# A change to a kernel

A Trainium2 kernel in Tile. Each change is traced through the code before it is run; then its result is given, and at the end why.

## The inputs

From the reference program:

~~~python
D_MODEL = 1024
BATCH = 1
SEQ = 256
DEPTH = 4
N_MIXERS = 3
MOBA_HEADS = 8
MOBA_HEAD_DIM = D_MODEL // MOBA_HEADS
MOBA_BLOCK = 256
MOBA_TOPK = 3
MOBA_Q_BLOCK = 64
SCONV_WIDTH = 3
GDN_HEADS = 8
GDN_HEAD_DIM = D_MODEL // GDN_HEADS
GDN_CONV_WIDTH = 4
GDN_CHUNK = 64
FFN_DIM = 2816
FFN_CONV_WIDTH = 3
NORM_EPS = 1e-6
NEG_INF = -1e30
N_MOBA = (DEPTH + 2) // 3
N_SCONV = (DEPTH + 1) // 3
N_GDN = DEPTH // 3
kernel_name = 'hybrid_moba_shortconv_gdn_convffn'
_drawn_inputs = setup_inputs
def setup_inputs(seed: int = 0) -> dict:
    key = jax.random.key(seed)
    ks = jax.random.split(key, 24)
    f32 = jnp.float32
    d = D_MODEL
    def dense(k, shape):
        return jax.random.normal(k, shape, f32) * (shape[-2] ** -0.5)
    def gain(k, shape):
        return 1.0 + 0.02 * jax.random.normal(k, shape, f32)
    def conv(k, shape):
        return jax.random.normal(k, shape, f32) * (shape[-2] ** -0.5)
    dt = jnp.exp(jax.random.uniform(ks[14], (N_GDN, GDN_HEADS), f32, math.log(1e-3), math.log(1e-1)))
    return {
        'x': jax.random.normal(ks[0], (BATCH, SEQ, d), f32),
        'mix_norm': gain(ks[1], (DEPTH, d)),
        'ffn_norm': gain(ks[2], (DEPTH, d)),
        'final_norm': gain(ks[3], (d,)),
        'moba_w_qkv': dense(ks[4], (N_MOBA, d, 3 * d)),
        'moba_w_o': dense(ks[5], (N_MOBA, d, d)),
        'sconv_w_in': dense(ks[6], (N_SCONV, d, 3 * d)),
        'sconv_conv': conv(ks[7], (N_SCONV, SCONV_WIDTH, d)),
        'sconv_w_out': dense(ks[8], (N_SCONV, d, d)),
        'gdn_w_in': dense(ks[9], (N_GDN, d, 4 * d + 2 * GDN_HEADS)),
        'gdn_conv': conv(ks[10], (N_GDN, GDN_CONV_WIDTH, 3 * d)),
        'gdn_a_log': jnp.log(jax.random.uniform(ks[11], (N_GDN, GDN_HEADS), f32, 1.0, 16.0)),
        'gdn_dt_bias': dt + jnp.log(-jnp.expm1(-dt)),
        'gdn_norm': gain(ks[12], (N_GDN, GDN_HEAD_DIM)),
        'gdn_w_o': dense(ks[13], (N_GDN, d, d)),
        'ffn_w_up': dense(ks[15], (DEPTH, d, 2 * FFN_DIM)),
        'ffn_conv': conv(ks[16], (DEPTH, FFN_CONV_WIDTH, 2 * FFN_DIM)),
        'ffn_w_down': dense(ks[17], (DEPTH, FFN_DIM, d)),
    }
def setup_inputs(seed=0):
    import zlib
    import numpy as np
    out = dict(_drawn_inputs(seed))
    spreads = {}
    factors = {}
    for name, (base, spread) in spreads.items():
        noise = np.random.default_rng([zlib.crc32(name.encode()), seed]).standard_normal(out[name].shape)
        drawn = base * np.exp(spread * noise) if base else spread * noise
        out[name] = jnp.asarray(drawn.astype(out[name].dtype))
    for name, factor in factors.items():
        out[name] = (out[name] * factor).astype(out[name].dtype)
    return out
~~~

## The kernel

This version passes the check below.

~~~python
from contextlib import ExitStack
import numpy as np
import concourse.bass as bass
import concourse.tile as tile
from concourse import mybir
from concourse._compat import with_exitstack
F32 = mybir.dt.float32
F32R = mybir.dt.float32r
AF = mybir.ActivationFunctionType
ALU = mybir.AluOpType
PSUM = bass.MemoryType.PSUM
P = 128
D = 1024
T = 256
DEPTH = 4
KB = D // P
H = 8
FFN = 2816
FB = FFN // P
EPS = 1e-6
CH = 8
CW = CH * P
N_MOBA, N_SCONV, N_GDN = 2, 1, 1
G_H = 4
BLK = 16
NB = 10
GDN_FILL = "q0 q1 q2 q3 q4 q5 q6 q7 v0 v1 v2 v3 z0 z1 z2 z3"
TILE = 0.327
LAG = 2.0
LQ, LI1, LI2, LV, LO = 6.0, 7.0, 10.0, 6.0, 6.0
PV_MIX = 0
PV_FFN = PV_MIX + DEPTH * KB
PV_FIN = PV_FFN + DEPTH * KB
PV_SC = PV_FIN + KB
PV_GC = PV_SC + 3 * KB
PV_FC = PV_GC + 4 * 3 * KB
PV_GN = PV_FC + DEPTH * 3 * 2 * FB
PV_N = PV_GN + 1
C_ID = 0
C_ONE = C_ID + P
C_BASE = C_ONE + P
C_TRI = C_BASE + 3 * P
C_NEG = C_TRI + P
C_BD = C_NEG + P
C_LV = C_BD + P
C_ST = C_LV + P
C_N = C_ST + 2 * H
def constants():
    i = np.arange(P)
    c = np.zeros((P, C_N), np.float32)
    c[:, C_ID:C_ID + P] = np.eye(P)
    c[:, C_ONE:C_ONE + P] = 1.0
    dist0 = i[:, None] - i[None, :]
    dist1 = P + i[:, None] - np.arange(2 * P)[None, :]
    base = np.concatenate([dist0, dist1], 1).astype(np.float32)
    c[:, C_BASE:C_BASE + 3 * P] = np.where(base >= 0, base, 1e33)
    c[:, C_TRI:C_TRI + P] = i[:, None] <= i[None, :]
    c[:, C_NEG:C_NEG + P] = np.where(i[None, :] >= i[:, None], 0.0, -1e30)
    c[:, C_ST:C_ST + 2 * H] = i[:, None] % (2 * H) == np.arange(2 * H)[None, :]
    c[:, C_BD:C_BD + P] = i[:, None] // BLK == i[None, :] // BLK
    c[:, C_LV:C_LV + P] = (c[:, C_BD:C_BD + P] == 0) & (i[:, None] // BLK == i[None, :] // BLK + 1) \
        & (i[:, None] // BLK % 2 == 1)
    return c
class Stream:
    RAW, AHEAD, FINE = 4, 4, 2
    def __init__(self, nc, pool, dram, n):
        self.nc, self.pool, self.dram, self.n = nc, pool, dram, n
        self.raw, self.parts = {}, {}
        self.loaded = self.split = self.piece = 0
        self.at = 0
    def pieces(self, c):
        n = 2 if c < self.FINE else 1
        return [slice(i * CW // n, (i + 1) * CW // n) for i in range(n)]
    def load_piece(self):
        c = self.loaded
        if c < self.n:
            if self.piece == 0:
                self.raw[c] = self.pool.tile([P, CW], F32, name="wraw", bufs=self.RAW)
            s = self.pieces(c)[self.piece]
            self.nc.sync.dma_start(out=self.raw[c][:, s], in_=self.dram[c][:, s])
            self.piece += 1
            if self.piece == len(self.pieces(c)):
                self.loaded, self.piece = c + 1, 0
    def load(self):
        c = self.loaded
        while self.loaded == c and c < self.n:
            self.load_piece()
    def convert(self):
        c = self.split
        if c < self.n:
            while self.loaded <= c:
                self.load()
            raw = self.raw.pop(c)
            hi = self.pool.tile([P, CW], F32R, name="whi", bufs=self.AHEAD + 1)
            lo = self.pool.tile([P, CW], F32R, name="wlo", bufs=self.AHEAD + 1)
            for s in self.pieces(c):
                self.nc.scalar.copy(hi[:, s], raw[:, s])
                self.nc.vector.tensor_sub(lo[:, s], raw[:, s], hi[:, s].bitcast(F32))
            self.parts[c] = (hi, lo)
            self.split += 1
            self.load()
    def take(self, n=1):
        c, o = divmod(self.at, CH)
        if o == 0:
            self.parts.pop(c - 1, None)
            while self.split < min(self.n, c + self.AHEAD):
                self.convert()
        self.at += n
        hi, lo = self.parts[c]
        s = slice(o * P, (o + n) * P)
        return hi[:, s], lo[:, s]
class Weave:
    def __init__(self):
        self.t, self.done, self.steps = 0.0, {}, []
    def set(self, name, lag=0.0):
        self.done[name] = self.t + lag
    def add(self, step):
        self.steps.append([self.t, step])
    def due(self, at):
        return max((self.done.get(n, 1e9) for n in at), default=self.t) if isinstance(at, tuple) else at
    def pump(self):
        while True:
            step = next((s for s in self.steps if self.due(s[0]) <= self.t), None)
            if step is None:
                return
            try:
                cost, wait = next(step[1])
                self.t += cost
                step[0] = wait if isinstance(wait, tuple) else self.t + wait
            except StopIteration:
                self.steps.remove(step)
    def until(self, at):
        while self.due(at) > self.t:
            self.t = min([self.due(at)] + [self.due(s[0]) for s in self.steps])
            assert self.t < 1e9, (at, [s[0] for s in self.steps])
            self.pump()
    def run(self, fill):
        for f in fill:
            if isinstance(f, tuple):
                self.until(f)
            else:
                self.t += f
            self.pump()
        while self.steps:
            self.until(min(self.due(s[0]) for s in self.steps))
            self.pump()
@with_exitstack
def trunk(ctx: ExitStack, tc: tile.TileContext, xT, wstream, pvec, cst, wba, hv, out, stop=99):
    nc = tc.nc
    V, S, G = nc.vector, nc.scalar, nc.gpsimd
    keep = ctx.enter_context(tc.tile_pool(name="keep", bufs=1))
    wpool = ctx.enter_context(tc.tile_pool(name="wpool", bufs=1))
    psum = ctx.enter_context(tc.tile_pool(name="psum", bufs=1, space=PSUM))
    tmp = ctx.enter_context(tc.tile_pool(name="tmp", bufs=2))
    x = keep.tile([P, KB, T], F32, name="x")
    xht = keep.tile([P, KB, T], F32R, name="xh")
    xlt = keep.tile([P, KB, T], F32R, name="xl")
    xh, xl = [[z[:, k, :] for k in range(KB)] for z in (xht, xlt)]
    pv = keep.tile([P, PV_N], F32, name="pv")
    cs = keep.tile([P, C_N], F32, name="cs")
    half8 = keep.tile([P, 2, 8], F32, name="half8")
    V.memset(half8[:, 0], -0.5)
    V.memset(half8[:, 1], 0.5)
    warm = keep.tile([P, 8], F32, name="warm")
    S.activation(warm, half8[:, 0], AF.Square)
    ws = Stream(nc, wpool, wstream, wstream.shape[0])
    nc.sync.dma_start(out=pv[:, :PV_SC], in_=pvec[:, :PV_SC])
    for k in range(0, KB, 2):
        nc.sync.dma_start(out=x[:, k:k + 2], in_=xT[:, k:k + 2])
        ws.load_piece()
    nc.sync.dma_start(out=cs[:, :C_TRI], in_=cst[:, :C_TRI])
    ws.load()
    nc.sync.dma_start(out=pv[:, PV_SC:], in_=pvec[:, PV_SC:])
    ws.load()
    nc.sync.dma_start(out=cs[:, C_TRI:], in_=cst[:, C_TRI:])
    class Tensor:
        last = None
        def matmul(self, *a, **k):
            self.last = nc.tensor.matmul(*a, **k)
        def transpose(self, *a, **k):
            self.last = nc.tensor.transpose(*a, **k)
    PE = Tensor()
    def after(inst):
        tc.add_manual_dep(inst.ins, PE.last.ins.name, mybir.DependencyInfo(
            mybir.DependencyClass.NoSync, mybir.DependencyReason.SCHED_ONLY), reason="a DMA's latency")
    ident = cs[:, C_ID:C_ID + P]
    tri = cs[:, C_TRI:C_TRI + P]
    ones = cs[:, C_ONE:C_ONE + P]
    def bank(tag, bufs=4):
        return psum.tile([P, 512], F32, name=tag, bufs=bufs)
    def col(c):
        return pv[:, c:c + 1]
    sums = []
    def feed(n, gain, square=True):
        xn = x[:, n, :]
        if gain is not None:
            S.activation(xh[n], xn, AF.Copy, scale=col(gain + n))
            V.scalar_tensor_tensor(xl[n], xn, col(gain + n), xh[n].bitcast(F32),
                                   op0=ALU.mult, op1=ALU.subtract)
        if square:
            squares(n)
    def squares(n):
        if n == 0:
            sums.clear()
        sq = tmp.tile([P, T], F32, name="sq", bufs=5)
        S.activation(sq, x[:, n, :], AF.Square)
        if 0 < n < KB - 2:
            G.tensor_add(sums[0], sums[0], sq)
        else:
            sums.append(sq)
    wv = Weave()
    ctx.enter_context(tc.manual_schedule(engines={mybir.EngineType.PE}))
    class Norm:
        def steps(self):
            wv.done.pop("norm", None)
            if not sums:
                for n in range(KB):
                    squares(n)
            ps = bank("sm")
            for i, sq in enumerate(sums):
                for j in range(2):
                    PE.matmul(ps[:, j:j + 1], lhsT=sq[:, j * P:(j + 1) * P], rhs=ones[:, 0:1],
                              start=(i == 0 and j == 0), stop=(i == 2), skip_group_check=True)
            ms = tmp.tile([P, 2], F32, name="ms")
            V.tensor_scalar(ms, ps[:, 0:2], 1.0 / D, EPS, op0=ALU.mult, op1=ALU.add)
            self.rt = tmp.tile([P, 2], F32, name="rt")
            G.tensor_tensor(self.rt, ms, half8[:, 0, 0:2], op=ALU.pow)
            yield 0.3, 1.5 * LAG
            pb = bank("sm")
            for j in range(2):
                PE.matmul(pb[:, j * P:(j + 1) * P], lhsT=self.rt[:, j:j + 1].to_broadcast([P, P]), rhs=ident,
                          start=True, stop=True)
            self.rb = tmp.tile([P, T], F32, name="rb")
            S.copy(self.rb, pb[:, :T])
            self.rb2 = self.rb.unsqueeze(1).to_broadcast([P, 2, T])
            wv.set("norm")
            yield 0.45, 0
    def product(ps, n, rh, rl, ks=None):
        for k in range(n):
            wh, wl = ws.take()
            PE.matmul(ps, lhsT=wh, rhs=rh[k], start=(k == 0), stop=False, skip_group_check=True)
            PE.matmul(ps, lhsT=wh, rhs=rl[k], start=False, stop=False, skip_group_check=True)
            PE.matmul(ps, lhsT=wl, rhs=rh[k], start=False, stop=(k == n - 1), skip_group_check=True)
            yield TILE
    def product2(ps, ks, n, rh, rl):
        for k in ks:
            for g in range(2):
                wh, wl = ws.take()
                po = ps[:, g * T:(g + 1) * T]
                first, last = k == 0 and g == 0, k == n - 1
                PE.matmul(po, lhsT=wh, rhs=rh[k], start=first, stop=False, skip_group_check=True)
                PE.matmul(po, lhsT=wh, rhs=rl[k], start=False, stop=False, skip_group_check=True)
                PE.matmul(po, lhsT=wl, rhs=rh[k], start=False, stop=last, skip_group_check=True)
            yield 2 * TILE
    def pairs(z):
        return z.rearrange("p (g t) -> p g t", g=2)
    def residual(n_k, rh, rl, gain, parts=1, needs=None):
        pss = {}
        for i in range(parts):
            ks = range(i * n_k // parts, (i + 1) * n_k // parts)
            if needs:
                yield needs[i]
            for n in range(0, KB, 2):
                if i == 0:
                    pss[n] = bank("mm")
                yield from product2(pss[n], ks, n_k, rh, rl)
                if i == parts - 1:
                    xn = x[:, n:n + 2, :]
                    V.tensor_add(xn, xn, pairs(pss[n]))
                    feed(n, gain)
                    feed(n + 1, gain)
    def split(dst_h, dst_l, src):
        S.copy(dst_h, src)
        V.tensor_sub(dst_l, src, dst_h.bitcast(F32))
    def conv(y, u, taps):
        S.activation(y, u, AF.Copy, scale=col(taps[0]))
        for d, c in enumerate(taps[1:], 1):
            V.scalar_tensor_tensor(y[:, d:], u[:, :T - d], col(c), y[:, d:], op0=ALU.mult, op1=ALU.add)
    def ffn(l, gain):
        base = PV_FC + l * 3 * 2 * FB
        nm = Norm()
        with tc.tile_pool(name=f"ffn{l}", bufs=1) as pool:
            ah = pool.tile([P, FB, T], F32R, name="ah")
            al = pool.tile([P, FB, T], F32R, name="al")
            def gate(j, ps):
                yield 0, ("norm",)
                u = pool.tile([P, 2, T], F32, name="u", bufs=2)
                V.tensor_mul(u, pairs(ps), nm.rb2)
                y = pool.tile([P, 2, T], F32, name="y", bufs=2)
                for g in range(2):
                    conv(y[:, g, :], u[:, g, :],
                         [base + k * 2 * FB + g * FB + j for k in (2, 1, 0)])
                S.activation(y[:, 0, :], y[:, 0, :], AF.Silu)
                a = pool.tile([P, T], F32, name="a", bufs=2)
                V.tensor_mul(a, y[:, 0, :], y[:, 1, :])
                split(ah[:, j, :], al[:, j, :], a)
            def fill():
                for j in range(FB):
                    ps = bank("mm")
                    yield from product2(ps, range(KB), KB, xh, xl)
                    if j == 0:
                        wv.add(nm.steps())
                    wv.add(gate(j, ps))
                yield from residual(FB, [ah[:, j, :] for j in range(FB)], [al[:, j, :] for j in range(FB)], gain)
            wv.run(fill())
    def moba(gain):
        scale = P ** -0.5
        nm = Norm()
        with tc.tile_pool(name="moba", bufs=1) as pool:
            rq = pool.tile([P, 2, T], F32, name="rq")
            pT = pool.tile([P, H, 3, P], F32, name="pT")
            v = pool.tile([P, 2, D], F32, name="v")
            oh = pool.tile([P, H, T], F32R, name="oh")
            ol = pool.tile([P, H, T], F32R, name="ol")
            rows = (slice(0, P), slice(P, 3 * P))
            def head(h, ps):
                yield 0, ("norm",)
                if h == 0:
                    V.tensor_scalar(rq[:, 0, :], nm.rb, -scale, None, op0=ALU.mult)
                    V.tensor_copy(rq[:, 1, :], nm.rb)
                qk = pool.tile([P, 2, T], F32, name="qk", bufs=2)
                V.tensor_mul(qk, pairs(ps), rq)
                nb = pool.tile([P, 3 * P], F32, name="nb", bufs=2)
                S.mul(nb, cs[:, C_BASE:C_BASE + 3 * P], 2.0 ** -(h + 1))
                yield 0, LAG
                sc = bank("sm")
                PE.matmul(sc[:, :P], lhsT=qk[:, 0, :P], rhs=qk[:, 1, :P], start=True, stop=True)
                PE.matmul(sc[:, P:3 * P], lhsT=qk[:, 0, P:], rhs=qk[:, 1, :], start=True, stop=True)
                p = pool.tile([P, 3 * P], F32, name="p", bufs=2)
                st = pool.tile([P, 6], F32, name="st", bufs=2)
                for i, s in enumerate(rows):
                    V.tensor_tensor_reduce(out=p[:, s], in0=sc[:, s], in1=nb[:, s], scale=1.0, scalar=3e38,
                                           op0=ALU.add, op1=ALU.min, accum_out=st[:, i:i + 1])
                    S.activation(p[:, s], p[:, s], AF.Exp, bias=st[:, i:i + 1], scale=-1.0,
                                 accum_out=st[:, 2 + i:3 + i])
                V.reciprocal(st[:, 4:6], st[:, 2:4])
                for i, s in enumerate(rows):
                    V.tensor_scalar(p[:, s], p[:, s], st[:, 4 + i:5 + i], None, op0=ALU.mult)
                yield 0.65, 2.5 * LAG
                pt = bank("sm")
                for i in range(3):
                    PE.transpose(pt[:, i * P:(i + 1) * P], p[:, i * P:(i + 1) * P], ident)
                S.copy(pT[:, h].rearrange("p a b -> p (a b)"), pt[:, :3 * P])
                wv.set(f"p{h}", LAG)
                yield 0.16, 0
            def mix(half, pss):
                for t in range(2):
                    S.activation(v[:, t, half * 512:(half + 1) * 512], pss[t], AF.Copy, scale=nm.rt[:, t:t + 1])
                yield 0, LAG
                for h in range(4 * half, 4 * half + 4):
                    yield 0, (f"p{h}",)
                    po = bank("sm")
                    hs = slice(h * P, (h + 1) * P)
                    PE.matmul(po[:, :T], lhsT=v[:, 0, hs], rhs=pT[:, h, 0:2, :], start=True, stop=False)
                    PE.matmul(po[:, P:T], lhsT=v[:, 1, hs], rhs=pT[:, h, 2, :], start=False, stop=True)
                    split(oh[:, h, :], ol[:, h, :], po[:, :T])
                    yield 0.65, 0
                wv.set(f"o{half}", LAG)
            def fill():
                for n in list(wv.done):
                    if n != "norm":
                        wv.done.pop(n)
                for h in range(H):
                    ps = bank("mm")
                    yield from product2(ps, range(KB), KB, xh, xl)
                    if h == 0:
                        wv.add(nm.steps())
                    wv.add(head(h, ps))
                for half in range(2):
                    pss = [bank("mm") for _ in range(2)]
                    for k in range(KB):
                        wh, wl = ws.take(4)
                        for t in range(2):
                            th, tl = xh[k][:, t * P:(t + 1) * P], xl[k][:, t * P:(t + 1) * P]
                            PE.matmul(pss[t], lhsT=th, rhs=wh, start=(k == 0), stop=False)
                            PE.matmul(pss[t], lhsT=tl, rhs=wh, start=False, stop=False)
                            PE.matmul(pss[t], lhsT=th, rhs=wl, start=False, stop=(k == KB - 1))
                        yield 4 * TILE
                    wv.add(mix(half, pss))
                yield from residual(H, [oh[:, h, :] for h in range(H)], [ol[:, h, :] for h in range(H)], gain,
                                    parts=2, needs=[("o0",), ("o1",)])
            wv.run(fill())
    def sconv(gain):
        nm = Norm()
        with tc.tile_pool(name="sconv", bufs=1) as pool:
            r2 = pool.tile([P, T], F32, name="r2")
            yh = pool.tile([P, KB, T], F32R, name="yh")
            yl = pool.tile([P, KB, T], F32R, name="yl")
            def gate(j, pcx, pb):
                yield 0, ("norm",)
                if j == 0:
                    V.tensor_mul(r2, nm.rb, nm.rb)
                c = pool.tile([P, T], F32, name="c", bufs=2)
                V.tensor_mul(c, pcx[:, :T], r2)
                V.tensor_mul(c, c, pcx[:, T:])
                y = pool.tile([P, T], F32, name="y", bufs=2)
                conv(y, c, [PV_SC + k * KB + j for k in (2, 1, 0)])
                V.tensor_mul(y, y, nm.rb)
                V.tensor_mul(y, y, pb[:, :T])
                split(yh[:, j, :], yl[:, j, :], y)
            def fill():
                for j in range(KB):
                    pcx, pb = bank("mm"), bank("mm")
                    yield from product2(pcx, range(KB), KB, xh, xl)
                    if j == 0:
                        wv.add(nm.steps())
                    yield from product(pb[:, :T], KB, xh, xl)
                    wv.add(gate(j, pcx, pb))
                yield from residual(KB, [yh[:, j, :] for j in range(KB)], [yl[:, j, :] for j in range(KB)], gain)
            wv.run(fill())
    def gdn(gain):
        nm = Norm()
        NS = 2 * G_H
        with tc.tile_pool(name="gdn", bufs=1) as pool, \
                tc.tile_pool(name="gdn_dram", bufs=2, space=bass.MemoryType.DRAM) as dram:
            wb = pool.tile([P, KB, 2 * H], F32, name="wb")
            hp = pool.tile([P, 2 * H], F32, name="hp")
            nc.sync.dma_start(out=wb, in_=wba)
            nc.sync.dma_start(out=hp, in_=hv)
            ws2 = pool.tile([P, KB, 4 * H], F32R, name="ws2")
            S.copy(ws2[:, :, :2 * H], wb)
            V.tensor_sub(ws2[:, :, 2 * H:], wb, ws2[:, :, :2 * H].bitcast(F32))
            bt = pool.tile([P, 2, H], F32, name="bt")
            g = pool.tile([P, 2, H], F32, name="g")
            gc = pool.tile([P, 3, H], F32, name="gc")
            dl = pool.tile([P, H], F32, name="dl")
            eg = pool.tile([P, H], F32, name="eg")
            neg = pool.tile([P, H], F32, name="neg")
            yh, yl = {}, {}
            def big(dt=F32):
                return pool.tile([P, NS, P], dt, name="big", bufs=NB)
            def taps(q, h):
                return [PV_GC + k * 3 * KB + q * KB + h for k in (3, 2, 1, 0)]
            def gates():
                e = pool.tile([P, 2, H], F32, name="e")
                ea = pool.tile([P, H], F32, name="ea")
                pg = bank("sm")
                for k in range(KB):
                    PE.matmul(pg[:4 * H, :T], lhsT=ws2[:, k, :], rhs=xh[k], start=(k == 0), stop=False)
                    PE.matmul(pg[:4 * H, :T], lhsT=ws2[:, k, :], rhs=xl[k], start=False, stop=(k == KB - 1))
                yield 1.75, ("norm",)
                gs = pool.tile([4 * H, T], F32, name="gs")
                S.copy(gs, pg[:4 * H, :T])
                yield 0, LAG
                pba = bank("sm")
                for t in range(2):
                    PE.matmul(pba[:, t * 16:(t + 1) * 16], lhsT=gs[:, t * P:(t + 1) * P],
                              rhs=cs[:4 * H, C_ST:C_ST + 2 * H], start=True, stop=True)
                for t in range(2):
                    V.tensor_scalar(bt[:, t, :], pba[:, t * 16:t * 16 + H], nm.rt[:, t:t + 1], None, op0=ALU.mult)
                    V.scalar_tensor_tensor(g[:, t, :], pba[:, t * 16 + H:t * 16 + 16], nm.rt[:, t:t + 1], hp[:, H:],
                                           op0=ALU.mult, op1=ALU.add)
                yield 0.1, 0
                S.activation(bt, bt, AF.Exp, scale=-1.0)
                S.activation(e, g, AF.Abs)
                S.activation(e, e, AF.Exp, scale=-1.0)
                S.activation(ea, hp[:, :H], AF.Exp)
                S.activation(e, e, AF.Ln, bias=1.0)
                V.tensor_scalar(bt, bt, 1.0, None, op0=ALU.add)
                V.reciprocal(bt, bt)
                V.scalar_tensor_tensor(g, g, 0.0, e, op0=ALU.max, op1=ALU.add)
                V.scalar_tensor_tensor(g, g, -1.0, ea.unsqueeze(1).to_broadcast([P, 2, H]),
                                       op0=ALU.mult, op1=ALU.mult)
                yield 0, 5 * LAG
                pg = bank("sm")
                PE.matmul(pg[:, 0:2 * H], lhsT=tri, rhs=g.rearrange("p a b -> p (a b)"), start=True, stop=False,
                          skip_group_check=True)
                PE.matmul(pg[:, 2 * H:3 * H], lhsT=ones, rhs=g[:, 0, :], start=False, stop=True,
                          skip_group_check=True)
                V.tensor_copy(gc.rearrange("p a b -> p (a b)"), pg[:, :3 * H])
                V.tensor_sub(dl, gc[:, 2, :], gc[:, 0, :])
                S.activation(dl, dl, AF.Exp)
                S.activation(eg, gc[:, 1, :], AF.Exp)
                V.tensor_scalar(neg, eg, -1.0, None, op0=ALU.mult)
                wv.set("gates")
                yield 0.1, LAG
                for s in halves:
                    yield from decays(s)
            class Half:
                def __init__(self, h0):
                    self.h0, self.y = h0, []
            def decays(s):
                s.dt = big().rearrange("p (a t) i -> p a t i", t=2)
                for a2 in range(0, G_H, 2):
                    pd = bank("sm")
                    for q in range(4):
                        h, t = s.h0 + a2 + q // 2, q % 2
                        PE.matmul(pd[:, q * P:(q + 1) * P], lhsT=g[:, t, h:h + 1].to_broadcast([P, P]),
                                  rhs=tri, start=True, stop=True)
                    for q in range(4):
                        a, t = a2 + q // 2, q % 2
                        V.scalar_tensor_tensor(s.dt[:, a, t, :], pd[:, q * P:(q + 1) * P],
                                               gc[:, t, s.h0 + a:s.h0 + a + 1], cs[:, C_NEG:C_NEG + P],
                                               op0=ALU.subtract, op1=ALU.add)
                    yield 0.9, 0
                S.activation(s.dt, s.dt, AF.Exp)
                wv.set(f"d{s.h0}")
            def queries_keys(h, ps):
                yield 0, ("norm",)
                u = pool.tile([P, 2, T], F32, name="u", bufs=4)
                V.tensor_mul(u, pairs(ps), nm.rb2)
                y = pool.tile([P, 2, T], F32, name="yqk", bufs=H)
                for q in range(2):
                    conv(y[:, q, :], u[:, q, :], taps(q, h))
                yield 0, (f"d{G_H}",)
                S.activation(y, y, AF.Silu)
                halves[h // G_H].y.append(y)
                wv.set(f"q{h}", LQ)
            def lengths(s):
                s.kt = pool.tile([P, G_H, P], F32, name="kt", bufs=2)
                s.rn = pool.tile([P, 2, NS], F32, name="rn", bufs=2)
                sj = pool.tile([P, 2, NS], F32, name="sj", bufs=2)
                sw = pool.tile([P, G_H], F32, name="sw", bufs=2)
                sm = pool.tile([P, 2, NS], F32, name="sums", bufs=2)
                for a in range(G_H):
                    yield 0, (f"q{s.h0 + a}",)
                    pt = bank("sm")
                    for i in range(4):
                        q, t = divmod(i, 2)
                        PE.transpose(pt[:, i * P:(i + 1) * P], s.y[a][:, q, t * P:(t + 1) * P], ident)
                    S.copy(s.kt[:, a, :], pt[:, 2 * P:3 * P])
                    for i in range(4):
                        q, t = divmod(i, 2)
                        m = 2 * a + t
                        jk = pool.tile([P, P], F32, name="jk", bufs=1)
                        S.activation(jk, pt[:, i * P:(i + 1) * P], AF.Square, accum_out=sm[:, q, m:m + 1])
                    yield 0.22, 0
                yield 0, ("gates",)
                V.tensor_scalar(sj[:, 0, :], sm[:, 0, :], EPS, float(P), op0=ALU.add, op1=ALU.mult)
                V.tensor_scalar(sj[:, 1, :], sm[:, 1, :], EPS, None, op0=ALU.add)
                for q in (1, 0):
                    G.tensor_tensor(s.rn[:, q, :], sj[:, q, :], half8[:, q, :], op=ALU.pow)
                s.sk = pool.tile([P, NS], F32, name="sk", bufs=2)
                V.reciprocal(s.sk, sj[:, 1, :])
                sk = s.sk.rearrange("p (a t) -> p t a", t=2)
                V.tensor_mul(sk, sk, bt[:, :, s.h0:s.h0 + G_H])
                V.tensor_mul(sw, sk[:, 0, :], dl[:, s.h0:s.h0 + G_H])
                V.tensor_mul(s.kt, s.kt, sw.unsqueeze(2).to_broadcast([P, G_H, P]))
                wv.set(f"l{s.h0}")
            def systems(s):
                s.aq = pool.tile([P, NS, 2, P], F32, name="aq", bufs=2)
                yield 0, (f"d{s.h0}",)
                for a in range(G_H):
                    y = s.y[a]
                    pk = bank("sm")
                    for t in range(2):
                        ts = slice(t * P, (t + 1) * P)
                        PE.matmul(pk[:, t * T:(t + 1) * T], lhsT=y[:, 1, ts], rhs=y[:, 0:2, ts],
                                  start=True, stop=True)
                    for t in range(2):
                        m = 2 * a + t
                        V.scalar_tensor_tensor(s.aq[:, m], pk[:, t * T:(t + 1) * T].rearrange(
                            "p (q i) -> p q i", q=2), s.sk[:, m:m + 1],
                            s.dt[:, a, t, :].unsqueeze(1).to_broadcast([P, 2, P]), op0=ALU.mult, op1=ALU.mult)
                    yield 0.87, 0.5 * LAG
                nb = P // BLK
                row = (BLK * P + BLK) * nb
                d1 = dram.tile([NS * row], F32, name="d1")
                nc.sync.dma_start(
                    out=d1.rearrange("(m x) -> m x", m=NS)[:, :P * P].rearrange("m (p c) -> p m c", p=P),
                    in_=s.aq[:, :, 1, :])
                s.d1 = d1
            def invert(s):
                nb, d1 = P // BLK, s.d1
                bl = pool.tile([NS * nb, BLK, BLK], F32, name="bl", bufs=1)
                with nc.allow_non_contiguous_dma(reason="16 values of a block's row"):
                    nc.sync.dma_start(
                        out=bl, in_=d1.rearrange("(q y) -> q y", q=NS * nb)[:, :BLK * P]
                        .rearrange("q (j c) -> q j c", j=BLK)[:, :, :BLK])
                xb = pool.tile([NS * nb, BLK, BLK], F32, name="xb", bufs=1)
                xm = pool.tile([NS * nb, BLK, BLK], F32, name="xm", bufs=1)
                G.memset(xb, 0.0)
                G.memset(xb.rearrange("p j i -> p (j i)")[:, ::BLK + 1], 1.0)
                yield 0, LI1
                after(V.tensor_scalar(xb[:, 0, 1:], bl[:, 0, 1:], -1.0, None, op0=ALU.mult))
                for k in range(1, BLK - 1):
                    n, r = k + 1, BLK - 1 - k
                    V.tensor_mul(xm[:, :n, :r], xb[:, :n, k:k + 1].to_broadcast([NS * nb, n, r]),
                                 bl[:, k:k + 1, k + 1:].to_broadcast([NS * nb, n, r]))
                    V.tensor_sub(xb[:, :n, k + 1:], xb[:, :n, k + 1:], xm[:, :n, :r])
                d2 = dram.tile([NS, nb, BLK, BLK], F32, name="d2")
                nc.sync.dma_start(out=d2.rearrange("m b j i -> (m b) j i"), in_=xb)
                xc = pool.tile([P, NS, BLK], F32, name="xc", bufs=1)
                with nc.allow_non_contiguous_dma(reason="16 values of a block's row"):
                    nc.sync.dma_start(out=xc, in_=d2.rearrange("m b j i -> (b j) m i"))
                s.xt = big()
                yield 0, LI2
                after(V.tensor_mul(s.xt.rearrange("p m (b i) -> p m b i", b=nb),
                             xc.unsqueeze(2).to_broadcast([P, NS, nb, BLK]),
                             cs[:, C_BD:C_BD + P].rearrange("p (b i) -> p b i", b=nb).unsqueeze(1)
                             .to_broadcast([P, NS, nb, BLK])))
                yield 0, LAG
            def upright(s):
                for m0 in range(0, NS, 4):
                    px = bank("sm")
                    for m in range(4):
                        PE.transpose(px[:, m * P:(m + 1) * P], s.xt[:, m0 + m, :], ident)
                    S.copy(s.xi[:, m0:m0 + 4, :].rearrange("p m i -> p (m i)"), px)
                yield 0.44, LAG
            def join16(s):
                s.xi = big()
                yield from upright(s)
                pms = {}
                for m0 in range(0, NS, 4):
                    pp = bank("sm")
                    for m in range(4):
                        PE.matmul(pp[:, m * P:(m + 1) * P], lhsT=s.aq[:, m0 + m, 1, :], rhs=s.xi[:, m0 + m, :],
                                  start=True, stop=True)
                    pms[m0] = pool.tile([P, 4, P], F32, name="m4", bufs=6)
                    V.tensor_mul(pms[m0], pp.rearrange("p (m i) -> p m i", m=4),
                                 cs[:, C_LV:C_LV + P].unsqueeze(1).to_broadcast([P, 4, P]))
                    yield 0.87, LAG / 2
                for m0 in range(0, NS, 4):
                    xt = s.xt[:, m0:m0 + 4, :]
                    pzt = bank("sm")
                    for m in range(4):
                        PE.matmul(pzt[:, m * P:(m + 1) * P], lhsT=pms[m0][:, m, :], rhs=xt[:, m, :],
                                  start=True, stop=True)
                    V.tensor_sub(xt, xt, pzt.rearrange("p (m i) -> p m i", m=4))
                    yield 0.87, LAG / 2
                yield from upright(s)
            def join_half(s, n, starts, lower):
                pp, pzt = bank("sm"), bank("sm")
                cols = lambda z, m: z[:, m * n:(m + 1) * n]
                wide = lambda z: z.rearrange("p (m i) -> p m i", m=NS)
                for b in starts:
                    up, dn = slice(b, b + n), slice(b + n, b + 2 * n)
                    for m in range(NS):
                        PE.matmul(cols(pp[dn], m), lhsT=s.aq[up, m, 1, dn], rhs=s.xi[up, m, up],
                                  start=True, stop=True)
                pm = pool.tile([P, NS, n], F32, name="m4", bufs=6)
                for b in starts:
                    dn = slice(b + n, b + 2 * n)
                    S.mul(pm[dn], wide(pp[dn, :NS * n]), -1.0)
                yield 0.43 * len(starts) * n / 32, LAG
                for b in starts:
                    up, dn = slice(b, b + n), slice(b + n, b + 2 * n)
                    for m in range(NS):
                        PE.matmul(cols(pzt[up], m), lhsT=pm[dn, m, :], rhs=s.xt[dn, m, dn], start=True, stop=True)
                    S.copy(s.xt[up, :, dn], wide(pzt[up, :NS * n]))
                    if b in lower:
                        pz = bank("sm")
                        for m in range(NS):
                            PE.matmul(cols(pz[dn], m), lhsT=s.xt[dn, m, dn], rhs=pm[dn, m, :],
                                      start=True, stop=True)
                        S.copy(s.xi[dn, :, up], wide(pz[dn, :NS * n]))
                yield 0.43 * (len(starts) + len(lower)) * n / 32, LAG
            def values(h, ps):
                s, a = halves[h // G_H], h % G_H
                yield 0, ("norm",)
                if a == 0:
                    s.r = big().rearrange("p (t a) i -> p t a i", t=2)
                u = pool.tile([P, 2, T], F32, name="u", bufs=4)
                V.tensor_mul(u, pairs(ps), nm.rb2)
                y = pool.tile([P, 2, T], F32, name="u", bufs=4)
                for q in range(2):
                    conv(y[:, q, :], u[:, q, :], taps(2, h + q))
                S.activation(y, y, AF.Silu)
                yield 0, LV
                yield 0, (f"l{s.h0}",)
                pt = bank("sm")
                for i in range(4):
                    q, t = divmod(i, 2)
                    PE.transpose(pt[:, i * P:(i + 1) * P], y[:, q, t * P:(t + 1) * P], ident)
                for i in range(4):
                    q, t = divmod(i, 2)
                    m = 2 * (a + q) + t
                    S.activation(s.r[:, t, a + q, :], pt[:, i * P:(i + 1) * P], AF.Copy,
                                 scale=s.rn[:, 1, m:m + 1])
                wv.set(f"v{h}", LAG)
                yield 0.22, 0
            def solve(s, t):
                pw = bank("sm")
                for a in range(G_H):
                    PE.matmul(pw[:, a * P:(a + 1) * P], lhsT=s.xt[:, 2 * a + t, :], rhs=s.r[:, t, a, :],
                              start=True, stop=True)
                w = pool.tile([P, G_H, P], F32, name="m4", bufs=6)
                S.copy(w.rearrange("p a i -> p (a i)"), pw)
                return w
            def scores(s, t, w):
                po = bank("sm")
                for a in range(G_H):
                    PE.matmul(po[:, a * P:(a + 1) * P], lhsT=s.aq[:, 2 * a + t, 0, :], rhs=w[:, a, :],
                              start=True, stop=True)
                return po
            def finish(s, t, o):
                if t == 0:
                    s.og = big().rearrange("p (a t) i -> p a t i", t=2)
                jk = pool.tile([P, P], F32, name="jk", bufs=1)
                f = pool.tile([P, 2, G_H], F32, name="f", bufs=2)
                for a in range(G_H):
                    m = 2 * a + t
                    S.activation(jk, o[:, a, :], AF.Square, scale=s.rn[:, 0, m:m + 1],
                                 accum_out=f[:, 0, a:a + 1])
                V.tensor_scalar(f[:, 0, :], f[:, 0, :], 1.0 / P, EPS, op0=ALU.mult, op1=ALU.add)
                G.tensor_tensor(f[:, 1, :], f[:, 0, :], half8[:, 0, :G_H], op=ALU.pow)
                V.tensor_mul(f[:, 1, :], f[:, 1, :], s.rn[:, 0, :].rearrange("p (a t) -> p t a", t=2)[:, t, :])
                on = pool.tile([P, G_H, P], F32, name="m4", bufs=6)
                V.tensor_mul(on, o, f[:, 1, :].unsqueeze(2).to_broadcast([P, G_H, P]))
                yield 0, 2 * LAG
                pt = bank("sm")
                for a in range(G_H):
                    PE.transpose(pt[:, a * P:(a + 1) * P], on[:, a, :], ident)
                S.copy(s.og[:, :, t, :], pt.rearrange("p (a i) -> p a i", a=G_H))
                if t == 1:
                    wv.set(f"f{s.h0}")
                yield 0.22, 0
            def half(s):
                yield from lengths(s)
                yield from systems(s)
                yield from invert(s)
                yield from join16(s)
                yield from join_half(s, 32, (0, 64), (0,))
                yield from join_half(s, 64, (0,), ())
                yield 0, (f"v{s.h0}", f"v{s.h0 + 2}")
                w = solve(s, 0)
                yield 0.87, LAG
                pst = bank("sm")
                for a in range(G_H):
                    PE.matmul(pst[:, a * P:(a + 1) * P], lhsT=s.kt[:, a, :], rhs=w[:, a, :], start=True, stop=True)
                st = pool.tile([P, G_H, P], F32, name="m4", bufs=6)
                S.copy(st.rearrange("p a i -> p (a i)"), pst)
                po = scores(s, 0, w)
                yield 1.74, LAG / 2
                wv.add(finish(s, 0, po.rearrange("p (a i) -> p a i", a=G_H)))
                ps = bank("sm")
                for a in range(G_H):
                    PE.matmul(ps[:, a * P:(a + 1) * P], lhsT=s.y[a][:, 1, P:], rhs=st[:, a, :],
                              start=True, stop=True)
                for a in range(G_H):
                    h = s.h0 + a
                    V.scalar_tensor_tensor(s.r[:, 1, a, :], ps[:, a * P:(a + 1) * P], neg[:, h:h + 1],
                                           s.r[:, 1, a, :], op0=ALU.mult, op1=ALU.add)
                pq = bank("sm")
                for a in range(G_H):
                    PE.matmul(pq[:, a * P:(a + 1) * P], lhsT=s.y[a][:, 0, P:], rhs=st[:, a, :],
                              start=True, stop=True)
                qs = pool.tile([P, G_H, P], F32, name="m4", bufs=6)
                V.tensor_mul(qs, pq.rearrange("p (a i) -> p a i", a=G_H),
                             eg[:, s.h0:s.h0 + G_H].unsqueeze(2).to_broadcast([P, G_H, P]))
                yield 1.74, LAG
                w = solve(s, 1)
                yield 0.87, LAG
                po = scores(s, 1, w)
                V.tensor_add(qs, qs, po.rearrange("p (a i) -> p a i", a=G_H))
                yield 0.87, LAG
                yield from finish(s, 1, qs)
                for h in range(s.h0, s.h0 + G_H, 2):
                    yield 0, (f"z{h}", f"f{s.h0}")
                    output(h)
                wv.set(f"o{s.h0 // G_H}", LO)
            zs = {}
            def gate(h, ps):
                yield 0, ("norm",)
                z = zs[h] = pool.tile([P, 2, T], F32, name="z", bufs=4)
                V.tensor_mul(z, pairs(ps), nm.rb2)
                S.activation(z, z, AF.Silu)
                wv.set(f"z{h}")
            def output(h):
                n, a = divmod(h, G_H)
                if a == 0:
                    yh[n], yl[n] = [big(F32R).rearrange("p (a t) i -> p a (t i)", t=2) for _ in range(2)]
                    for b in range(G_H):
                        yhs[h + b], yls[h + b] = yh[n][:, b, :], yl[n][:, b, :]
                z = zs.pop(h)
                o2 = halves[n].og[:, a:a + 2].rearrange("p a t i -> p a (t i)")
                V.scalar_tensor_tensor(z, o2, col(PV_GN), z, op0=ALU.mult, op1=ALU.mult)
                split(yh[n][:, a:a + 2, :], yl[n][:, a:a + 2, :], z)
            halves = [Half(0), Half(G_H)]
            yhs, yls = {}, {}
            def fill():
                for n in list(wv.done):
                    if n != "norm":
                        wv.done.pop(n)
                for job in GDN_FILL.split():
                    n = int(job[1:])
                    ps = bank("mm")
                    yield from product2(ps, range(KB), KB, xh, xl)
                    if job == "q0":
                        wv.add(nm.steps())
                        wv.add(gates())
                        wv.add(half(halves[0]))
                        wv.add(half(halves[1]))
                    wv.add({"q": queries_keys, "v": values, "z": gate}[job[0]](n if job[0] == "q" else 2 * n, ps))
                yield from residual(KB, yhs, yls, gain, parts=2, needs=[("o0",), ("o1",)])
            wv.run(fill())
    for n in range(KB):
        feed(n, PV_MIX, square=False)
    subs = []
    for l in range(DEPTH):
        kind = l % 3
        subs.append((lambda g, l=l, kind=kind: moba(g) if kind == 0 else sconv(g) if kind == 1
                     else gdn(g), PV_FFN + l * KB))
        subs.append((lambda g, l=l: ffn(l, g), PV_MIX + (l + 1) * KB if l + 1 < DEPTH else None))
    for n, (f, g) in enumerate(subs):
        if n >= stop:
            break
        f(g)
    if stop < 99:
        nc.sync.dma_start(out=out, in_=x)
        return
    nm = Norm()
    wv.add(nm.steps())
    wv.run([])
    fin = ctx.enter_context(tc.tile_pool(name="fin", bufs=4))
    for n in range(KB):
        o = fin.tile([P, T], F32, name="o")
        V.scalar_tensor_tensor(o, x[:, n, :], col(PV_FIN + n), nm.rb, op0=ALU.mult, op1=ALU.mult)
        (nc.sync if n % 2 else nc.scalar).dma_start(out=out[:, n], in_=o)
def tiles(w, cols):
    k = w.shape[0] // P
    t = w.reshape(k, P, w.shape[1] // P, P).transpose(2, 0, 1, 3)
    return t[np.asarray(cols)].reshape(-1, P, P)
def turns(t, n, g):
    return t.reshape(-1, g, n, P, P).transpose(0, 2, 1, 3, 4)
def parted(t):
    return t.reshape(KB // 2, 2, KB // 2, 2, P, P).transpose(1, 0, 2, 3, 4, 5)
def pack(t):
    return t.reshape(-1, CH, P, P).transpose(0, 2, 1, 3).reshape(-1, P, CW)
def layout(a):
    a = {k: np.asarray(v) for k, v in a.items()}
    parts = []
    n_of = [0, 0, 0]
    for l in range(DEPTH):
        kind = l % 3
        j = n_of[kind]
        n_of[kind] += 1
        if kind == 0:
            w = a["moba_w_qkv"][j]
            parts.append(pack(turns(tiles(w, [c for h in range(H) for c in (h, H + h)]), KB, 2)))
            v = w[:, 2 * D:].reshape(KB, P, 2, 4, P).transpose(2, 0, 3, 1, 4).reshape(-1, P, P)
            parts.append(pack(v))
            parts.append(pack(parted(turns(tiles(a["moba_w_o"][j], range(KB)), KB, 2))))
        elif kind == 1:
            w = a["sconv_w_in"][j]
            cx = turns(tiles(w, [c for i in range(KB) for c in (KB + i, 2 * KB + i)]), KB, 2)
            b = tiles(w, range(KB)).reshape(KB, KB, P, P)
            parts.append(pack(np.concatenate([cx.reshape(KB, 2 * KB, P, P), b], 1)))
            parts.append(pack(turns(tiles(a["sconv_w_out"][j], range(KB)), KB, 2)))
        else:
            w = a["gdn_w_in"][j][:, :4 * D]
            cols = []
            for job in GDN_FILL.split():
                n = int(job[1:])
                cols += {"q": [n, H + n], "v": [2 * H + 2 * n, 2 * H + 2 * n + 1],
                         "z": [3 * H + 2 * n, 3 * H + 2 * n + 1]}[job[0]]
            parts.append(pack(turns(tiles(w, cols), KB, 2)))
            parts.append(pack(parted(turns(tiles(a["gdn_w_o"][j], range(KB)), KB, 2))))
        parts.append(pack(turns(tiles(a["ffn_w_up"][l], [c for i in range(FB) for c in (i, FB + i)]), KB, 2)))
        parts.append(pack(turns(tiles(a["ffn_w_down"][l], range(KB)), FB, 2)))
    cols = lambda z: z.reshape(-1, P).T
    pvec = np.concatenate([cols(a[k]) for k in ("mix_norm", "ffn_norm", "final_norm", "sconv_conv",
                                                "gdn_conv", "ffn_conv", "gdn_norm")], 1)
    return {
        "xT": np.ascontiguousarray(a["x"][0].T.reshape(KB, P, T).transpose(1, 0, 2)),
        "wstream": np.concatenate(parts, 0),
        "pvec": np.ascontiguousarray(pvec),
        "cst": constants(),
        "wba": np.ascontiguousarray(a["gdn_w_in"][0][:, 4 * D:].reshape(KB, P, 2 * H).transpose(1, 0, 2)),
        "hv": np.ascontiguousarray(np.broadcast_to(
            np.concatenate([a["gdn_a_log"][0], a["gdn_dt_bias"][0]])[None], (P, 2 * H))),
    }
def kernel(**inputs):
    import concourse.bacc as bacc
    from concourse.bass_utils import run_bass_kernel_spmd
    arrays = layout(inputs)
    nc = bacc.Bacc("TRN2", target_bir_lowering=False, num_devices=1)
    args = [nc.dram_tensor(n, v.shape, mybir.dt.from_np(v.dtype), kind="ExternalInput").ap()
            for n, v in arrays.items()]
    args.append(nc.dram_tensor("out", (P, KB, T), F32, kind="ExternalOutput").ap())
    with tile.TileContext(nc) as tc:
        trunk(tc, *args)
    r = run_bass_kernel_spmd(nc, [arrays], core_ids=[0])
    got = r.results[0]["out"]
    return np.ascontiguousarray(got.transpose(1, 0, 2).reshape(D, T).T)[None]
~~~

## The check

Each version is built for the chip and then run in the instruction-level simulator with its race detector on. The run must end, and the outputs must be finite and agree with the reference within bounds. A version can fail by a data race, a semaphore race, a deadlock, NaN or inf, wrong values, a read of memory that it has not written, or a refusal by the build. The simulator fills memory that was never written with NaN and refuses most reads of bytes that still belong to an earlier tile. Tile gives a tile its slot at its first write; tiles of one tag take their slots in the order in which the code first writes them, while other ready work may be reordered; a deadlock over slots is found when the kernel is built.

## Change 1, to the kernel above

~~~diff
--- before.py
+++ after.py
@@ -573,11 +573,12 @@
                 G.memset(xb.rearrange("p j i -> p (j i)")[:, ::BLK + 1], 1.0)
                 yield 0, LI1
                 after(V.tensor_scalar(xb[:, 0, 1:], bl[:, 0, 1:], -1.0, None, op0=ALU.mult))
-                for k in range(1, BLK - 1):
-                    n, r = k + 1, BLK - 1 - k
-                    V.tensor_mul(xm[:, :n, :r], xb[:, :n, k:k + 1].to_broadcast([NS * nb, n, r]),
-                                 bl[:, k:k + 1, k + 1:].to_broadcast([NS * nb, n, r]))
-                    V.tensor_sub(xb[:, :n, k + 1:], xb[:, :n, k + 1:], xm[:, :n, :r])
+                with tc.tile_critical():
+                    for k in range(1, BLK - 1):
+                        n, r = k + 1, BLK - 1 - k
+                        V.tensor_mul(xm[:, :n, :r], xb[:, :n, k:k + 1].to_broadcast([NS * nb, n, r]),
+                                     bl[:, k:k + 1, k + 1:].to_broadcast([NS * nb, n, r]))
+                        V.tensor_sub(xb[:, :n, k + 1:], xb[:, :n, k + 1:], xm[:, :n, :r])
                 d2 = dram.tile([NS, nb, BLK, BLK], F32, name="d2")
                 nc.sync.dma_start(out=d2.rearrange("m b j i -> (m b) j i"), in_=xb)
                 xc = pool.tile([P, NS, BLK], F32, name="xc", bufs=1)
~~~

### Trace

1. The diff has one hunk, in `invert(s)`.
   - It wraps the loop `for k in range(1, BLK - 1)` in `with tc.tile_critical():`.
   - The body keeps its `V.tensor_mul` into `xm` and `V.tensor_sub` into `xb`. Operands: SBUF tiles `xb`, `xm`, `bl`, tags of the same names, `bufs=1`, shape [64, 16, 16].
   - No PSUM bank, index, shape or printed semaphore changes. The `after(...)` line stays outside before the block; the `d2` DMA stays outside after it.

2. Shapes by hand, with `BLK = 16`, `NS = 8`, `nb = 8`, so `NS * nb` is 64 partitions.
   - k=1: n=2, r=14. The mul writes `xm[:, :2, :14]` from `xb[:, :2, 1:2]` and `bl[:, 1:2, 2:]`; the sub updates `xb[:, :2, 2:]`.
   - k=7: n=8, r=8. The mul reads `xb[:, :8, 7:8]`; the sub updates `xb[:, :8, 8:]`.
   - k=14: n=15, r=1. The mul writes `xm[:, :15, :1]`; the sub updates `xb[:, :15, 15:]`.
   - That is 14 trips and 28 VectorE instructions. Every read of `xm` covers what the same trip wrote, so in program order the arithmetic is unchanged and no unwritten bytes are read.

3. Do the block's inputs arrive before it? `bl` comes by DMA, `xb` by two `G.memset` calls and the `after(V.tensor_scalar(xb[:, 0, 1:], ...))` line. All lie outside the block and are traced as ordinary instructions. The block is one unit for scheduling, so its dependencies on outside work can be placed ahead of it. Nothing printed drops those edges, so this question finds no fault at the entry.

4. Can the block deadlock over slots? `xm` is first written inside it, with `bufs=1`. The second half's `xm` needs the first half's released, and the first half's last `xm` reader is `V.tensor_sub` at k=14 of its own block, earlier on VectorE. `bl` and `xb` get their slots before the block, and the first half's last reader of `xb` is the `d2` DMA, which needs nothing from the second half. No cycle forms. PE's manual order pins no instruction of the block, because the block holds only VectorE instructions.

5. What orders the instructions inside the block? A critical section is the construct for custom synchronization: its contents are atomic to the scheduler, and the waits inside are the author's. The automatic protection for VectorE inputs in different quadrants is likewise withdrawn inside it. The body prints no semaphore, no `.then_inc` and no `wait_ge`.

6. Is one engine's program order enough for the mul and the sub? At k=1 `V.tensor_mul(xm[:, :2, :14], ...)` writes 28 elements per partition, and the very next VectorE instruction, `V.tensor_sub(xb[:, :2, 2:], xb[:, :2, 2:], xm[:, :2, :14])`, reads the same 28. The Trainium skill's VectorE page says the pipeline drain does not make a same-engine read-after-write safe: without a semaphore between two consecutive VectorE instructions, the tail of a tile just written was measured stale. The pair is adjacent, with no intervening instruction, so this suspicion stays open as a real hazard.

7. The loop-carried pair has the same shape. The sub at k=1 writes `xb[:, :2, 2:]`; the next instruction, the mul at k=2, reads `xb[:, :3, 2:3]`, which includes column 2 of rows 0 and 1. The mul at k=2 also overwrites `xm[:, :3, :13]`, overlapping what the k=1 sub reads. At k=14 the mul writes `xm[:, :15, :1]` and the sub reads it at once. So 14 mul-to-sub and 13 sub-to-mul edges carry data with no printed wait.

8. Would quadrants hold the next instruction back? All operands start at partition 0, so the held condition does not arise from a quadrant change among these instructions, and neither body instruction has a pointer scalar or an accumulator. Nothing there orders the chain.

9. The exit: the `d2` DMA reads all of `xb` after the block. As an outside access it depends on the block, whose last instruction is the sub at k=14. No separate fault is established there. Whether the block's completion covers its earlier writes is left out of the printed lines, and it is not needed.

10. Weighing: space, shapes, entry inputs and slots are unaffected. The deciding fault is the chain in steps 6 and 7. Outside the block, automatic tracking would put waits on these edges; inside it none is printed. The first meeting is the `xm` read at k=1 in the first half's `invert`, on every schedule, since the 28 instructions sit back to back. A race detector should report two unordered accesses to `xm` before stale finite values could reach the output comparison. The remaining doubt is whether the builder still tracks dependencies inside the section. The forecast is a data race on `xm`, with the `xb` pairs behind it.

Verdict before the run: it fails with a data race (chance of passing: 22 in 100).

### Result

The version failed with a data race.

~~~text
RaceCondition: Single-core race (core 0)
READ(xm_7918) without proper synchronization with prior op WRITE(xm_7918) which is DVE instruction #817, but this READ is only synchronized with DVE instructions through #816.
Prior Instruction I-8029 : DVE TensorTensor out=[dt.float32@xm_7918_set:[[256, 64], [16, 2], [1, 14]]] in=[dt.float32@xb_7917_set+1:[[256, 64], [16, 2], [0, 14]], dt.float32@bl_7915_set+18:[[256, 64], [0, 2], [1, 14]]] op=AluOpType.mult 
Current Instruction I-8030 : DVE TensorTensor out=[dt.float32@xb_7917_set+2:[[256, 64], [16, 2], [1, 14]]] in=[dt.float32@xb_7917_set+2:[[256, 64], [16, 2], [1, 14]], dt.float32@xm_7918_set:[[256, 64], [16, 2], [1, 14]]] op=AluOpType.subtract 
~~~

## Trying a fix

Step 6 found it: write I-8029, DVE #817, is the k=1 `V.tensor_mul` into `xm`; read I-8030 is its `V.tensor_sub`, synchronized only through #816. A repair that keeps the section must supply a wait or an explicit drain inside it, including for step 7's `xb` edges.

~~~diff
--- before.py
+++ after.py
@@ -146,5 +146,5 @@
             self.pump()
 @with_exitstack
-def trunk(ctx: ExitStack, tc: tile.TileContext, xT, wstream, pvec, cst, wba, hv, out, stop=99):
+def trunk(ctx: ExitStack, tc: tile.TileContext, xT, wstream, pvec, cst, wba, hv, out, stop=99, sem=None):
     nc = tc.nc
     V, S, G = nc.vector, nc.scalar, nc.gpsimd
@@ -561,4 +561,9 @@
                     in_=s.aq[:, :, 1, :])
                 s.d1 = d1
+            linked = [0]
+            def link(inst):
+                inst.then_inc(sem, 1)
+                linked[0] += 1
+                V.wait_ge(sem, linked[0])
             def invert(s):
                 nb, d1 = P // BLK, s.d1
@@ -577,7 +582,7 @@
                     for k in range(1, BLK - 1):
                         n, r = k + 1, BLK - 1 - k
-                        V.tensor_mul(xm[:, :n, :r], xb[:, :n, k:k + 1].to_broadcast([NS * nb, n, r]),
-                                     bl[:, k:k + 1, k + 1:].to_broadcast([NS * nb, n, r]))
-                        V.tensor_sub(xb[:, :n, k + 1:], xb[:, :n, k + 1:], xm[:, :n, :r])
+                        link(V.tensor_mul(xm[:, :n, :r], xb[:, :n, k:k + 1].to_broadcast([NS * nb, n, r]),
+                                          bl[:, k:k + 1, k + 1:].to_broadcast([NS * nb, n, r])))
+                        link(V.tensor_sub(xb[:, :n, k + 1:], xb[:, :n, k + 1:], xm[:, :n, :r]))
                 d2 = dram.tile([NS, nb, BLK, BLK], F32, name="d2")
                 nc.sync.dma_start(out=d2.rearrange("m b j i -> (m b) j i"), in_=xb)
@@ -870,6 +875,6 @@
             for n, v in arrays.items()]
     args.append(nc.dram_tensor("out", (P, KB, T), F32, kind="ExternalOutput").ap())
-    with tile.TileContext(nc) as tc:
-        trunk(tc, *args)
+    with nc.semaphore() as sem, tile.TileContext(nc) as tc:
+        trunk(tc, *args, sem=sem)
     r = run_bass_kernel_spmd(nc, [arrays], core_ids=[0])
     got = r.results[0]["out"]
~~~

Each of the 28 instructions per half raises `sem` on completion, and a wait for the running count precedes the next, closing every `xm` and `xb` edge and the exit. Two halves reach 56 in code order, and each increment follows the preceding wait. The semaphore outlives the Tile context, so it is not reused. The remaining risk is how the section's own signalling combines with `.then_inc`. A pass is likely. Chance of passing: 73 in 100.

The patched version passed the check.

The run confirms that 28 counted waits per half, reaching 56 over both, order the chain inside the section; the patched version was not run on a chip. This cures the fault and keeps the critical section whole. The final wait of each half orders no pair inside its block, only what follows the block; no fault was shown at the exit, and no run tested that wait alone. The one counter relies on the halves being emitted in traced order.

## Why change 1 failed

Inside `tc.tile_critical()` the author supplies the waits; program order on one engine does not make a just-written tile safe to read. The first half of the rule is borne out by the race report, the second by the Trainium skill's VectorE page. Before the change, the two lines stood outside any critical section, where generated semaphores ordered them.

A chip is exposed: the page measured stale tails between consecutive DVE instructions on trn2. This exact pair on a chip is not run.

The trace in hindsight. Step 6 decided it, and step 5 found that no wait is printed inside the section. Step 5's absence of automatic waits was an inference, and step 10 kept it as a doubt; the race report settles it for the reported pair. The `xb` pairs of step 7 are likely races too, but the failing run stopped before them; the patched version puts a wait on them as well, so its pass does not show whether they would have been reported. Step 9 left the exit open, and the patched version's last wait covers it without showing that it was needed.

To carry over. When a block of dependent instructions is wrapped in `tc.tile_critical()`, check each write and following read inside it for a wait or an explicit drain that orders them, directly or through other waits, even when all run on VectorE: program order there does not make the written data safe to read. Check each overwrite in the same way against the earlier accesses to those bytes, such as the k=2 mul's overwrite of `xm` in step 7, and where the block spans several engines, against those on the other engines as well.
